# A change to a kernel

A Trainium2 kernel in raw Bass. Each change is traced through the code before it is run; then its result is given, and at the end why.

## The inputs

From the reference program:

~~~python
D_MODEL = 2048
BATCH = 1
SEQ = 256
DEPTH = 1
D_MIX = D_MODEL
C_CONV = D_MIX // 2
HEAD_DIM = 64
N_HEADS = (D_MIX - C_CONV) // HEAD_DIM
N_KV = 2
GROUP = N_HEADS // N_KV
ATTN_W = N_HEADS * HEAD_DIM
KV_W = N_KV * HEAD_DIM
CONV_WIDTH = 31
WINDOW = 128
BLOCK = 128
LN_EPS = 1e-5
NEG_INF = -1e30
DEEPNORM_ALPHA = (2 * DEPTH) ** 0.25
DEEPNORM_BETA = (8 * DEPTH) ** -0.25
SPLIT_SIZES = (C_CONV, C_CONV, C_CONV, ATTN_W, KV_W, KV_W, ATTN_W)
D_IN = sum(SPLIT_SIZES)
SPLIT_POINTS = tuple(int(p) for p in np.cumsum(SPLIT_SIZES)[:-1])
MEM_LEN = 256
EPS = 1e-6
NEG = -1e30
BIG = 1e30
NSA_HEADS = 8
NSA_KV_HEADS = 2
NSA_GROUP = NSA_HEADS // NSA_KV_HEADS
NSA_DK = 128
NSA_DV = 128
CMP_LEN = 32
CMP_STRIDE = 16
CMP_HIDDEN = 256
SEL_BLOCK = 64
SEL_TOP = 16
WINDOW_2 = 512
NSA_QBLOCK = 64
GLA_HEADS = 4
GLA_DK = 128
GLA_DV = 256
GLA_GATE_RANK = 16
GLA_GATE_NORM = 16.0
GLA_CHUNK = 64
D_MIX_2 = NSA_HEADS * NSA_DV + GLA_HEADS * GLA_DV
MEM_HEADS = 4
MEM_DH = 128
def setup_inputs(seed=0):
    out = dict(first_inputs(seed))
    for name, value in second_inputs(seed + 1).items():
        if name != "x":
            out[name + "_2"] = value
    return out
def setup_inputs(seed=0):
    import zlib
    import numpy as np
    out = dict(_drawn_inputs(seed))
    spreads = {}
    factors = {'b_in': 7.48,
     'conv_b': 6.968,
     'conv_ln_g': 2.712,
     'conv_ln_b': 8.0,
     'sinks': 8.0,
     'g_q_2': 2.92,
     'g_kc_2': 7.798,
     'g_ks_2': 5.559,
     'g_kw_2': 5.297,
     'b_gk_2': 3.714,
     'g_gla_out_2': 3.132,
     'g_cross_2': 8.0,
     'g_mem_2': 8.0,
     'g_cq_2': 8.0,
     'g_ck_2': 8.0,
     'g_ffn_2': 8.0}
    for name, (base, spread) in spreads.items():
        noise = np.random.default_rng([zlib.crc32(name.encode()), seed]).standard_normal(out[name].shape)
        drawn = base * np.exp(spread * noise) if base else spread * noise
        out[name] = jnp.asarray(drawn.astype(out[name].dtype))
    for name, factor in factors.items():
        out[name] = (out[name] * factor).astype(out[name].dtype)
    return out
~~~

## The kernel

This version passes the check below. Parts that the changes do not touch are left out, as marked.

~~~python
from contextlib import ExitStack
import concourse.bass as bass
from concourse import mybir
P = 128
ALU = mybir.AluOpType
ACT = mybir.ActivationFunctionType
F32 = mybir.dt.float32
F32R = mybir.dt.float32r
I32 = mybir.dt.int32
U8 = mybir.dt.uint8
AX_X = mybir.AxisListType.X
T = 256
# ... lines 13 to 15 left out
NG = 512
STEP = 2
CHUNK = 4
LEAD = 3
NSLOT = 4
NRAW = 4
# ... lines 22 to 43 left out
def stack_kernel(nc, a, out):
    w_in, w_out, w_in2, w_out2 = a["w_in"][0], a["w_out"][0], a["w_in_2"][0], a["w_out_2"][0]
    groups = []
    def group(name, w, col, n, kt=KT, k0=0, x0=0, opens=True, closes=True, tiles=None, starts=(True, True)):
        tiles = list(range(x0, x0 + kt)) if tiles is None else tiles
        starts = [opens and st for st in starts]
        groups.append(dict(name=name, w=w, col=col, n=n, kt=kt, k0=k0, x0=x0, opens=opens, closes=closes, tiles=tiles,
                           starts=starts, ns=kt // STEP))
    SEVEN = (0, 1, 2, 3, 4, 5, 6)
    TILES7 = tuple(range(8, 12))
    rest = [k for k in range(KT) if k not in TILES7]
    def seven_products(name, w, cols_):
        groups.append(dict(name=name, w=w, cols=cols_, n=NG, kt=0, opens=False, closes=False, ns=len(SEVEN) + 1))
    def output_groups(name, w):
        for j in range(2):
            group(f"{name}{j}first", w, NG * j, NG, kt=KT // 2, closes=False)
# ... lines 60 to 63 left out
    for j in range(2):
        group(f"cm{j}first", w_in, T * j, 512, kt=CHUNK, closes=False)
    for j in range(2):
        group(f"cm{j}", w_in, T * j, 512, kt=KT - CHUNK, k0=CHUNK, x0=CHUNK, opens=False)
    for name, col, n in (("q0", 3 * C, 512), ("q1", 3 * C + 512, 512), ("kv", 4 * C, 256),
# ... lines 69 to 71 left out
        group(name, w_in, col, n)
    output_groups("wo", w_out)
    group("mk", a["w_ck_2"][0], 0, NG)
    for name, col, n in (("ncmp", 1024, 512), ("nq0", 0, 512), ("nq1", 512, 512), ("nslc", 1536, 512),
# ... lines 76 to 78 left out
        group(name, w_in2, col, n)
# ... lines 80 to 85 left out
    PARTS = ((0, 6), (6, 5))
    for part, (g0, n) in enumerate(PARTS):
        for j in range(g0, g0 + n):
            if j >= 1:
                seven_products(f"fs{j}", a["w_gu_2"][0], (NG * j, FF + NG * j))
# ... lines 91 to 95 left out
        if part == 0:
            for j in range(4):
                group(f"fd{part}{j}", a["w_down_2"][0], NG * j, NG, kt=4 * n, k0=4 * g0)
        else:
            early, late = 4 * (n - 1), 4
            group("fd10first", a["w_down_2"][0], 0, NG, kt=early, k0=4 * g0, closes=False)
            group("fd11first", a["w_down_2"][0], NG, NG, kt=late, k0=4 * g0, closes=False)
            group("fd10", a["w_down_2"][0], 0, NG, kt=late, k0=4 * g0 + early, x0=early, opens=False)
            group("fd11", a["w_down_2"][0], NG, NG, kt=early, k0=4 * g0 + late, x0=late, opens=False)
            for j in (2, 3):
                group(f"fd{part}{j}", a["w_down_2"][0], NG * j, NG, kt=4 * n, k0=4 * g0)
    down = (("fd00", "fd01", "fd02", "fd03"), ("fd10first", "fd11first", "fd10", "fd11", "fd12", "fd13"))
    at_step = opened = 0
    G = {g["name"]: g for g in groups}
    for i, g in enumerate(groups):
        g["i"], g["s0"] = i, at_step
        at_step += g["ns"]
        if "cols" in g:
# ... lines 114 to 117 left out
        else:
            first_half = G[g["name"] + "first"]
# ... lines 120 to 125 left out
    for g in groups:
        if "cols" in g:
            g["c0"] = len(chunks)
            for col, done in zip(g["cols"], (6, 7)):
                src = g["w"].rearrange("(k p) n -> p k n", p=P)[:, TILES7[0]:TILES7[0] + CHUNK, col:col + NG]
                chunks.append(dict(src=src, n=NG, k=CHUNK, step=g["s0"], group=g, done=g["s0"] + done))
        for c in range(g["kt"] // CHUNK):
            k = g["k0"] + CHUNK * c
            if g["name"][:2] in ("fg", "fu"):
                k = g["tiles"][CHUNK * c]
            if g["w"] is w_out:
                k = (k + KT // 2) % KT
            src = g["w"].rearrange("(k p) n -> p k n", p=P)[:, k:k + CHUNK, g["col"]:g["col"] + g["n"]]
            chunks.append(dict(src=src, n=g["n"], k=CHUNK, step=g["s0"] + 2 * c, group=g, done=g["s0"] + 2 * c + 2))
            if g["name"].startswith("cm"):
                chunks[-1]["halves"] = [g["w"][:, h * C:(h + 1) * C].rearrange("(k p) n -> p k n", p=P)[
                    :, k:k + CHUNK, g["col"]:g["col"] + T] for h in range(2)]
            g.setdefault("c0", len(chunks) - 1)
            for i, (name, j) in enumerate(compress_after):
                if g["s0"] + STEP * c == G[name]["s0"] + j // STEP * STEP + 4:
                    chunks.append(dict(src=compress_src[i], n=256, k=8, step=None, group=None, direct=i))
    direct_chunks = [i for i, c in enumerate(chunks) if c["step"] is None]
    chunk_of_step, half_of_step, product_of, sums_before = {}, {}, {}, {}
    for i, c in enumerate(chunks):
        if c["step"] is not None and "cols" not in c["group"]:
            for h in range(2):
                chunk_of_step[c["step"] + h], half_of_step[c["step"] + h] = i, h
# ... lines 153 to 163 stand in the diff
    with ExitStack() as ctx:
        def sem(name):
            return ctx.enter_context(nc.semaphore(name))
        def place(name, kib, shape, dt=F32):
            return nc.alloc_sbuf_tensor_at(name, shape, dt, offset=int(kib * KIB))
# ... lines 169 to 173 left out
        raw = put("raw", 0, [P, NRAW, CHUNK * NG])
        hi = put("hi", 32, [P, NSLOT, STEP * NG], F32R)
        lo = put("lo", 48, [P, NSLOT, STEP * NG], F32R)
# ... lines 177 to 191 left out
        cols = const("cols", [P, 197])
# ... lines 193 to 207 left out
        ps_g = [[ctx.enter_context(nc.psum_tensor(f"ps_g{p}{t}", [P, NG], F32)) for t in range(TT)]
                for p in range(2)]
        ps_m = [ctx.enter_context(nc.psum_tensor(f"ps_m{i}", [P, NG], F32)) for i in range(4)]
        s_raw = [sem(f"raw_landed{i}") for i in range(NRAW)]
        s_first = [sem(f"first_k_tiles_landed{k}") for k in range(STEP)]
# ... lines 213 to 217 left out
        s_lo = sem("lo_ready")
# ... lines 219 to 236 left out
        def wait_raw(e, chunk, later=None):
            turns = 0 if later is None else plus(later, 16 * later[1] // (CHUNK // STEP * NRAW))
            in_halves = sum("halves" in ch for ch in chunks[chunk % NRAW:chunk + 1:NRAW])
            e.wait_ge(s_raw[chunk % NRAW], 16 * (chunk // NRAW + 1 + in_halves) + turns)
        def step_view(buf, s):
            n = step_cols[s]
# ... lines 243 to 250 stand in the diff
            return 2 if s + 1 in nulls else 1
        def pair_of(g):
            return g["pair"]
        def evacuated(e, g, later=None):
            e.wait_ge(s_free[pair_of(g)], TT * (g["turn"] + 1) + plus(later, TT))
        def psum_ready(e, g, later=None):
            e.wait_ge(s_used, g["s0"] + g["ns"] + plus_steps(later))
# ... lines 258 to 270 left out
        def build_pe(pe, name, src, before=None, only=None, later=None):
            u0, n = builds[name]
            turn = UNITS_GU if name.startswith("gu") else 4
            for u in (range(n) if only is None else only):
                if u0 + u >= turn:
                    pe.wait_ge(s_xl, u0 + u - turn + 1 + plus(later, UNITS_GU))
                    if before is not None:
                        before(u)
                elif before is not None:
                    before(u)
# ... lines 281 to 285 left out
        def build_act(act, name, dst, gain=None, before=None, only=None, later=None, offset=None):
            n = builds[name][1]
            for u in (range(n) if only is None else only):
                act.wait_ge(s_xt, by_pe[name] + u + 1 + plus(later, UNITS_GU))
                if before is not None:
                    before(u)
# ... lines 292 to 303 left out
        def build_dve(dve, name, dst_hi, dst_lo, gain=None, only=None, later=None):
            u0, n = builds[name]
            for u in (range(n) if only is None else only):
                dve.wait_ge(s_xh, u0 + u + 1 + plus(later, UNITS_GU))
                bank = build_bank(name, u)
                if gain is None:
                    dve.tensor_tensor(dst_lo(2 * u, 2).rearrange("p k t -> p (k t)"), bank[:],
                                      dst_hi(2 * u, 2).rearrange("p k t -> p (k t)").bitcast(F32),
                                      ALU.subtract).then_inc(s_xl, 1)
                else:
                    for k in range(2):
                        last = dve.scalar_tensor_tensor(
                            out=dst_lo(2 * u + k, 1).rearrange("p k t -> p (k t)"), in0=bank[:, k * T:(k + 1) * T],
                            scalar=gain(2 * u + k), in1=dst_hi(2 * u + k, 1).rearrange("p k t -> p (k t)").bitcast(F32),
                            op0=ALU.mult, op1=ALU.subtract)
# ... lines 319 to 329 left out
        def gemm(pe, g, j, opH, opL, before=None, later=None, used=1, each=None):
# ... lines 331 to 333 left out
            if before is not None:
                before(j)
            pe.wait_ge(s_hi, s + 1 + plus_steps(later))
            pe.wait_ge(s_lo, s + 1 + plus_steps(later))
            n = g["n"]
            for k in range(STEP):
                wh = step_view(hi, s)[:, k * n:(k + 1) * n]
                wl = step_view(lo, s)[:, k * n:(k + 1) * n]
                kk = STEP * j + k
# ... lines 343 to 346 left out
                for t in range(TT):
                    first = g["starts"][t] and here == 0
# ... lines 349 to 351 left out
                    pe.matmul(dst, xh, wh, start=first, stop=False)
# ... lines 353 to 356 left out
        def gemm_half(pe, g, j, opH, opL, t):
            s = g["s0"] + j
            pe.wait_ge(s_hi, s + 1)
            pe.wait_ge(s_lo, s + 1)
            n = g["n"]
            for k in range(STEP):
                wh = step_view(hi, s)[:, k * n:(k + 1) * n]
                wl = step_view(lo, s)[:, k * n:(k + 1) * n]
                kk = STEP * j + k
# ... lines 366 to 372 left out
        def gemm_T(pe, g, j, before=None):
# ... lines 374 to 376 left out
            if before is not None:
                before(j)
            n = g["n"]
            for k in range(STEP):
# ... lines 381 to 383 left out
                elif s > 0 and k == 0 or s == 0:
                    pe.wait_ge(s_hi, s + 1)
                    pe.wait_ge(s_lo, s + 1)
                kk = STEP * j + k
                first, final = g["opens"] and kk == 0, g["closes"] and kk == g["kt"] - 1
                kk += g["x0"]
                for ct in range(n // P):
# ... lines 391 to 393 left out
                    pe.matmul(dst, wh, aH[:, kk, :], start=first and ct % 2 == 0, stop=False)
# ... lines 395 to 397 left out
        def split_hi(act, s, later=None):
# ... lines 399 to 402 left out
                    act.wait_ge(s_first[k], 32)
                    act.copy(step_view(hi, s)[:, k * NG:(k + 1) * NG], raw_view(s)[:, k * NG:(k + 1) * NG]).then_inc(done, 1)
                return
            wait_raw(act, chunk_of_step[s], later)
            if s >= NSLOT:
# ... lines 408 to 413 stand in the diff
                return
            if s == 0:
                for k, made, done in ((0, s_first_hi, s_first_lo), (1, s_hi, s_lo)):
                    c = slice(k * NG, (k + 1) * NG)
                    dve.wait_ge(made, 1)
                    dve.tensor_tensor(step_view(lo, s)[:, c], raw_view(s)[:, c], step_view(hi, s)[:, c].bitcast(F32),
                                      ALU.subtract).then_inc(done, 1)
                return
            dve.wait_ge(s_hi, s + 1 + plus_steps(later))
            if s >= NSLOT:
                dve.wait_ge(s_used, s - NSLOT + 1 + plus_steps(later))
            dve.tensor_tensor(step_view(lo, s), raw_view(s), step_view(hi, s).bitcast(F32),
# ... lines 426 to 448 stand in the diff
            i = bias_groups.index(name)
            e.wait_ge(s_bias[i % 2], 16 * (i // 2 + 1))
            return bias[:, i % 2, :G[name]["n"]]
        q_sb = put("q_sb", 112, [P, TT, C])
        qT = put("qT", 120, [P, 8, T])
# ... lines 454 to 542 left out
        pT2 = [put(f"pT2_{i}", at, [P, 6, P]) for i, at in enumerate((200.75, 182.75))]
# ... lines 544 to 598 left out
        sg = put("sg", 160, [P, TT, NG])
        hn = put("hn", 164, [P, TT, NG])
# ... lines 601 to 607 left out
        fB = [put("fB0", 184, [P, TT, NG]), put("fB1", 197.75, [P, TT, NG])]
        fT = [put("fT0", 188, [P, 4, T]), put("fT1", 192, [P, 4, T])]
        tsH = put("tsH", 192, [P, 4, STEP, P], F32R)
        tsL = put("tsL", 196, [P, 4, STEP, P], F32R)
        ts = put("ts", 200, [P, 4, STEP, P])
# ... lines 613 to 618 stand in the diff
        s_q1 = sem("first_product_copied")
        s_q = sem("product_banks_evacuated")
        s_sg = sem("gates_through_silu")
        s_fb = sem("ffn_blocks_transposed")
        s_fw = [sem(f"ffn_blocks_stored{i}") for i in range(2)]
# ... lines 624 to 703 left out
        def _(sp):
            def load(c, src=None, later=None):
                ch = chunks[c]
                if c >= NRAW:
                    old = chunks[c - NRAW]
                    if old["step"] is None:
                        sp.wait_ge(s_direct, old["direct"] + 1)
                    else:
                        sp.wait_ge(s_lo, old["done"])
                dst = raw[:, c % NRAW, :ch["k"] * ch["n"]].rearrange("p (k n) -> p k n", k=ch["k"])
                if "halves" in ch:
                    for ks, landed in (((0, 1), s_first[0]), ((1, STEP), s_first[1]), ((STEP, CHUNK), s_raw[0])
                                       ) if c == 0 else (((0, CHUNK), s_raw[c % NRAW]),):
# ... lines 717 to 719 left out
                else:
                    sp.dma_start(dst, ch["src"] if src is None else src).then_inc(s_raw[c % NRAW], 16)
            for c, ch in enumerate(chunks[:G["fg0"]["c0"]]):
                g = ch["group"]
                if g is not None and g["name"] == "q0" and c == g["c0"]:
                    sp.dma_start(mem_rows[:], a["mem_2"][0].rearrange("(t p) d -> p t d", p=P)).then_inc(s_memr, 16)
                if g is not None and g["name"] == "nq1" and c == g["c0"]:
                    sp.wait_ge(bias_used, 4)
                    sp.dma_start(w_gk2[:], a["w_gk2_2"][0]).then_inc(s_p2, 16)
                    for i, w in enumerate(("w_ck2_2", "w_cv2_2")):
                        sp.dma_start(w_c2[:, i], a[w][0].rearrange("(k p) n -> p k n", p=P)).then_inc(s_p2, 16)
                if c in X_BEFORE:
                    q = X_BEFORE.index(c)
# ... lines 733 to 735 left out
                if g is not None and g["name"] in bias_groups and c == g["c0"]:
                    i = bias_groups.index(g["name"])
# ... lines 738 to 742 left out
                    sp.dma_start(bias[:, i % 2, :g["n"]], b[g["col"]:g["col"] + g["n"]].partition_broadcast(P)
                                 ).then_inc(s_bias[i % 2], 16)
                load(c)
                if g is not None and g["name"] in ("wo3", "mk") and c == g["c0"]:
                    i = ("wo3", "mk").index(g["name"])
# ... lines 748 to 750 left out
            for c in range(G["fg0"]["c0"], len(chunks)):
# ... lines 752 to 767 left out
        def _(pool):
# ... lines 769 to 785 left out
            def layer_two_constants():
# ... lines 787 to 799 left out
                own(pool.tensor_scalar(distc[:], distc[:], 15.5, 1.0, ALU.add, ALU.mult))
# ... lines 801 to 859 left out
                    for t in range(TT):
                        pool.dma_start(turned3[i, :, :, :, t, q, :].rearrange("b r k c -> r k b c"),
                                       fB[i][32 * q:32 * q + 32, t, :].rearrange("r (k b c) -> r k b c", k=4, b=4)
                                       ).then_inc(s_fw[i], 16)
            for i in range(2):
# ... lines 865 to 870 stand in the diff
                    for t in range(TT):
                        pool.dma_start(turned[:, :, :, t, q, :].rearrange("b r k c -> r k b c"),
                                       hb[32 * q:32 * q + 32, t, :].rearrange("r (k b c) -> r k b c", k=4, b=4)
                                       ).then_inc(s_hw, 16)
# ... lines 875 to 880 stand in the diff
        KT_AT = after_kv + 2
        pair_slot = {after_kv + 4 + 3 * u: u for u in range(HEADS // 2)}
        SM, EX, PT, PV, NM = 1, 2, 3, 5, 7
        GATE = [G["ag1"]["s0"] + 3, G["ga0"]["s0"] + 2]
        LN = G["ga1"]["s0"] + 3
# ... lines 886 to 894 left out
        def _(pe):
# ... lines 896 to 991 left out
            for g in groups[:13]:
                for j in range(g["ns"]):
# ... lines 994 to 1006 left out
                    if p - 1 in GATE:
                        h = GATE.index(p - 1)
# ... lines 1009 to 1025 left out
            def y_operand(first, second):
                return lambda k, n: first[:, k:k + n, :] if k < 8 else second[:, k - 8:k - 8 + n, :]
            for g in groups[13:19]:
# ... lines 1029 to 1048 left out
            def rows_T(srcs, ready):
                unit_begin(ready)
                for i, s in enumerate(srcs):
# ... lines 1052 to 1057 left out
            def direct(n):
# ... lines 1059 to 1065 left out
                for l in range(8):
                    q = 32 * (l % 4)
                    last = pe.matmul(ps_m[3 - i][q:q + 32, 0:T], kp[:, i, 8 * c + l],
                                     raw[:, chunk % NRAW, l * T:(l + 1) * T], start=(c == 0 and l < 4),
# ... lines 1070 to 1212 left out
            for g in groups[20:33]:
                for j in range(g["ns"]):
# ... lines 1215 to 1223 left out
                    if here in compress_after:
                        direct(compress_after.index(here))
# ... lines 1226 to 1281 left out
            def cross_T(buf, h, rows=None):
# ... lines 1283 to 1287 left out
                for i, (hh, t) in enumerate([(hh, t) for hh in (h, h + 1) for t in range(TT)]):
# ... lines 1289 to 1291 left out
            for g in groups[33:39]:
# ... lines 1293 to 1389 left out
            def product(i, j):
                g = G[f"fs{i}"]
                step = g["s0"] + j
                gate, up = [ps_g[pair_of(G[f"{side}{i}"])] for side in ("fg", "fu")]
# ... lines 1394 to 1404 left out
                if j == 2:
                    pe.wait_ge(s_tsl, 1)
                    if g["n7"] >= 1:
                        pe.wait_ge(s_q, g["n7"])
                if j == 6:
                    pe.wait_ge(s_free[pair_of(G[f"fu{i}"])], TT * G[f"fu{i}"]["turn"])
                pe.wait_ge(s_hi, step + 1)
                pe.wait_ge(s_lo, step + 1)
# ... lines 1413 to 1420 left out
                last.then_inc(s_used, steps_done(step))
# ... lines 1422 to 1430 left out
            for part, (g0, n) in enumerate(PARTS):
                for i in range(g0, g0 + n):
                    gate_up(i)
                for name in down[part]:
                    g = G[name]
                    for j in range(g["ns"] - (NSLOT if name == "fd13" else 0)):
                        gemm(pe, g, j, A(guH), A(guL),
                             (lambda j: pe.wait_ge(s_gul, g0 + (g["x0"] // STEP + j) // 2 + 1))
# ... lines 1439 to 1447 left out
        def _(act):
# ... lines 1449 to 1507 left out
            def col(c):
                return cols[:, c:c + 1]
            def squares(src, sums, scratch, count, ts=range(TT)):
                for t in ts:
                    act.activation(scratch, src[:, t, :], ACT.Square, accum_out=sums[:, t:t + 1]).then_inc(s_sqs, 1)
# ... lines 1513 to 1861 left out
            def gate_up(i, hidden=None):
# ... lines 1863 to 1866 left out
                for j in range(g["ns"]):
                    split_hi(act, g["s0"] + j + LEAD)
                    if i >= 1 and j == 2:
                        psum_ready(act, G[f"fs{i}"])
                        act.wait_ge(s_hb, i)
                        act.copy(sg[:, 0, :], ps_m[0][:]).then_inc(s_q1, 1)
# ... lines 1873 to 1880 left out
                for j in range(u["ns"]):
# ... lines 1882 to 1888 left out
                    if i == 0 and j == 3:
                        act.wait_ge(s_ts, 1)
# ... lines 1891 to 1900 left out
            for part, (g0, n) in enumerate(PARTS):
                for i in range(g0, g0 + n):
                    gate_up(i, i - 1 if i > g0 else None)
                first = G[down[part][0]]["s0"]
# ... lines 1905 to 1909 left out
        def _(dve):
            def link(ins):
                n_dve[0] += 1
                ins.then_inc(s_dve, 1)
                dve.wait_ge(s_dve, n_dve[0])
# ... lines 1915 to 1924 left out
            dve.tensor_copy(cols[:], ps_m[2][:, 0:197]).then_inc(s_colsb, 1)
# ... lines 1926 to 1941 left out
            def evac_gate(j):
# ... lines 1943 to 1945 left out
                for t in range(TT):
                    dve.tensor_tensor(stg[:, t, :], ps_g[pair_of(g)][t][:], b, ALU.add).then_inc(s_free[pair_of(g)], 1)
# ... lines 1948 to 1959 left out
            def conv(n):
                for j, k, c in conv_order[conv_at[0]:conv_at[0] + n]:
# ... lines 1962 to 1969 left out
                    if k == 0:
                        dve.tensor_scalar(cT[:, ct, :], src, w, cols[:, CB + ct:CB + ct + 1], ALU.mult,
                                          ALU.add).then_inc(s_conv, 1)
                    else:
                        dve.wait_ge(s_conv, i - 1)
                        dve.scalar_tensor_tensor(out=cT[:, ct, :], in0=src, scalar=w, in1=cT[:, ct, :],
                                                 op0=ALU.mult, op1=ALU.add).then_inc(s_conv, 1)
# ... lines 1977 to 2008 left out
            def center(h):
                dve.wait_ge(s_lns, 2)
                four = cT[:, 4 * h:4 * h + 4, :]
                dve.tensor_tensor(four, four, ps_m[0][:, 0:T].unsqueeze(1).to_broadcast([P, 4, T]),
                                  ALU.subtract).then_inc(s_lnd, 1)
            def conv_rstd():
                dve.wait_ge(s_lns, 4)
                dve.tensor_scalar(rstd_sb[:], ps_m[2][:, 0:T], LN_EPS, None, ALU.add).then_inc(s_lnv, 1)
# ... lines 2017 to 2026 left out
            def conv_lo(q):
                dve.wait_ge(s_ych, q + 1)
                dve.tensor_tensor(aL[:, 8 + 2 * q:10 + 2 * q, :], cT[:, 2 * q:2 * q + 2, :],
                                  aH[:, 8 + 2 * q:10 + 2 * q, :].bitcast(F32), ALU.subtract).then_inc(s_ycl, 1)
# ... lines 2031 to 2151 left out
            def variance(ap, n, eps=EPS):
                dve.tensor_scalar(ap, ap, 1.0 / n, eps, ALU.mult, ALU.add).then_inc(s_var, 1)
            first = G["mk"]["s0"]
# ... lines 2155 to 2157 left out
            def layer_norm_rows(c0, c1):
                for t in range(TT):
                    last = dve.scalar_tensor_tensor(out=x[:, t, c0:c1], in0=x[:, t, c0:c1], scalar=mean_ln[:, t:t + 1],
                                                    in1=ln_rows[:, 0, c0:c1], op0=ALU.subtract, op1=ALU.mult)
                link(last)
                for t in range(TT):
                    last = dve.scalar_tensor_tensor(out=x[:, t, c0:c1], in0=x[:, t, c0:c1], scalar=var_ln[:, t:t + 1],
                                                    in1=ln_rows[:, 1, c0:c1], op0=ALU.mult, op1=ALU.add)
                last.then_inc(s_xn, 1)
            def h_lo(us):
                build_dve(dve, "h", A(aH), A(aL), lambda k: cols[:, GM + k:GM + k + 1], only=us)
            layer_norm_rows(0, T)
            keep_up(first + 1)
            layer_norm_rows(T, NG)
            keep_up(first + 2)
            layer_norm_rows(NG, 2 * NG)
            keep_up(first + 3)
            h_lo([0, 1])
            keep_up(first + 5)
            layer_norm_rows(2 * NG, 3 * NG)
            keep_up(first + 6)
            h_lo([2, 3])
            keep_up(first + 8)
            layer_norm_rows(3 * NG, D)
            keep_up(first + 9)
            h_lo([4, 5])
            keep_up(first + 11)
            h_lo([6, 7])
            keep_up(G["ncmp"]["s0"] + 6)
            link(dve.tensor_scalar(colq, cols[:, GQ:GQ + 1], float(DK) ** -0.5, None, ALU.mult))
            dve.wait_ge(s_act, 4)
            link(dve.tensor_tensor(ss, ss_parts[:, 0], ss_parts[:, 1], ALU.add))
# ... lines 2190 to 2200 left out
            def head_squares(rows, scratch, sums):
                link(dve.tensor_tensor(scratch, rows, rows, ALU.mult))
                link(dve.tensor_reduce(sums, scratch, AX_X, ALU.add))
            def q_rows(i):
                evac_rows(f"nq{i}", lambda t: nq[:, t, 4 * i:4 * i + 4, :].rearrange("p h d -> p (h d)"))
                rows = nq[:, :, 4 * i:4 * i + 4, :]
                sums = ss_q[:, i].rearrange("p (t h) -> p t h", t=TT)
                p = G[f"nq{i}"]["s0"] + 8
                keep_up(p + 1)
                head_squares(rows, stg2[:].rearrange("p t (h d) -> p t h d", h=4), sums)
# ... lines 2211 to 2213 left out
                dve.tensor_tensor(rows, rows, sums.unsqueeze(3).to_broadcast([P, TT, 4, DK]),
                                  ALU.mult).then_inc(s_t2s, 1)
            def kv_rows(i, name, v_):
# ... lines 2217 to 2223 left out
                sums = ss_k[:, i].rearrange("p (t h) -> p t h", t=TT)
                head_squares(rows, stg2[:, :, T:2 * T].rearrange("p t (h d) -> p t h d", h=KVH), sums)
# ... lines 2226 to 2228 left out
                dve.tensor_tensor(rows, rows, sums.unsqueeze(3).to_broadcast([P, TT, KVH, DK]),
# ... lines 2230 to 2236 left out
            dve.tensor_reduce(fold[:], ident[:].rearrange("p (a b) -> p b a", b=32), AX_X, ALU.add)
# ... lines 2238 to 2240 left out
            for i, (src, pe0) in enumerate(((kcT, PEK), (vcT, PEV))):
                dve.wait_ge(s_t2c, i + 1)
                for h in range(2):
                    for kv in range(KVH):
                        last = dve.tensor_tensor(
                            kp[:, i, 16 * h:16 * h + 16, kv * NCMP:(kv + 1) * NCMP],
                            src[:, kv, 16 * h:16 * h + 16 * NCMP].rearrange("p (n b) -> p b n", b=16),
                            cols[:, pe0 + 16 * h:pe0 + 16 * h + 16].unsqueeze(2).to_broadcast([P, 16, NCMP]), ALU.add)
# ... lines 2249 to 2257 left out
            link(dve.tensor_reduce(ss_c, sq_c[:], AX_X, ALU.add))
# ... lines 2259 to 2269 left out
            for h in range(QH):
                last = dve.scalar_tensor_tensor(out=pc[:, :, h, 0:NCMP], in0=distc[:, :, 0:NCMP],
                                                scalar=2.0 ** -(h + 1), in1=src[:, :, h, 0:NCMP], op0=ALU.mult,
                                                op1=ALU.add)
# ... lines 2274 to 2277 left out
            dve.tensor_tensor(pcv, pcv, mxc.unsqueeze(2).to_broadcast([P, TT * QH, NCMP]), ALU.subtract).then_inc(s_csm, 1)
            keep_up(G["nwin"]["s0"] + 6)
            dve.wait_ge(s_cexp, 1)
            link(dve.tensor_reduce(denc, pcv, AX_X, ALU.add))
# ... lines 2282 to 2295 left out
            def softmax2(u):
# ... lines 2297 to 2300 left out
                link(dve.scalar_tensor_tensor(out=sS2[:, u % 2, :], in0=dist2[:], scalar=2.0 ** -(h + 1),
                                              in1=ps_m[2][:, 0:3 * P], op0=ALU.mult, op1=ALU.add))
# ... lines 2303 to 2314 left out
            def normalize2(u):
# ... lines 2316 to 2321 left out
                for t in range(TT):
                    last = dve.scalar_tensor_tensor(out=yn[:, t, h, :], in0=ps_m[1 + 2 * (u % 2)][:, t * DK:(t + 1) * DK],
                                                    scalar=rden2[:, u, t:t + 1], in1=yn[:, t, h, :], op0=ALU.mult,
                                                    op1=ALU.add)
# ... lines 2326 to 2333 left out
            for t in range(TT):
                dve.scalar_tensor_tensor(out=gates[:, t, :], in0=ps_g[pair_of(g)][t][:, 0:24], scalar=r2[:, t:t + 1],
                                         in1=bgate[:], op0=ALU.mult, op1=ALU.add)
# ... lines 2337 to 2351 left out
            for i in range(4, 31):
# ... lines 2353 to 2356 left out
                if i == 28:
                    dve.wait_ge(s_z, 3)
                    link(dve.scalar_tensor_tensor(out=gz[:], in0=gz[:], scalar=0.0, in1=QK[1][:], op0=ALU.min, op1=ALU.subtract))
                if i in (29, 30):
                    for h in (2 * i - 58, 2 * i - 57):
                        last = dve.tensor_tensor_scan(gb[:, h, :], ones[:], gz[:, h * T:(h + 1) * T], 0.0, ALU.mult, ALU.add)
# ... lines 2363 to 2384 left out
            def level_diff(i):
# ... lines 2386 to 2389 left out
                dve.tensor_tensor(e_[:, :, 0, :], ref, b_[:, :, 0, :], ALU.subtract)
                dve.tensor_tensor(e_[:, :, 1, :], b_[:, :, 1, :], ref, ALU.subtract).then_inc(s_gE, 1)
# ... lines 2392 to 2446 left out
            def y2_lo(us):
                build_dve(dve, "y2", y2_hi_at, y2_lo_at,
                          lambda k: cols[:, GNS:GNS + 1] if k < 8 else cols[:, GGL + k % 2:GGL + k % 2 + 1], only=us)
# ... lines 2450 to 2476 left out
            def residual(name, later=None):
# ... lines 2478 to 2480 left out
                for t in range(TT):
                    c = x[:, t, bass.ds(j * NG + plus(later, 2 * NG), NG)]
                    dve.tensor_tensor(c, c, ps_g[pair_of(g)][t][:], ALU.add).then_inc(s_free[pair_of(g)], 1)
            def hq_lo(u):
                build_dve(dve, "hq", A(aH), A(aL), lambda k: cols[:, GC + k:GC + k + 1], only=[u])
# ... lines 2486 to 2527 left out
            link(dve.tensor_scalar(colcq, cols[:, GCQ:GCQ + 1], float(DK) ** -0.5, None, ALU.mult))
# ... lines 2529 to 2561 left out
            def oc_lo(u):
                dve.wait_ge(s_och, u + 1)
                dve.tensor_tensor(ocL[:, u, :], head_bank(u)[:, T:], ocH[:, u, :].bitcast(F32), ALU.subtract
# ... lines 2565 to 2574 left out
            def hf_lo(us):
                build_dve(dve, "hf", A(aH), A(aL), lambda k: cols[:, GF + k:GF + k + 1], only=us)
            def turned_lo(i):
                dve.wait_ge(s_fh, i + 1)
                for k in range(8 + 4 * i, 12 + 4 * i):
                    last = dve.scalar_tensor_tensor(out=aL[:, k, :], in0=fT[i][:, k - 8 - 4 * i, :],
                                                    scalar=cols[:, GF + k:GF + k + 1], in1=aH[:, k, :].bitcast(F32),
                                                    op0=ALU.mult, op1=ALU.subtract)
# ... lines 2583 to 2599 left out
                dve.reciprocal(ss_x3, ss_x3).then_inc(s_ffs, 1)
                dve.wait_ge(s_ffs, 1)
            def token_sums():
                for k in range(CHUNK):
                    last = dve.tensor_scalar(fT[0][:, k, :], fT[0][:, k, :], cols[:, GF + 8 + k:GF + 9 + k], None, ALU.mult)
# ... lines 2605 to 2614 stand in the diff
                                  tsH[:].rearrange("p s k t -> p (s k t)").bitcast(F32), ALU.subtract).then_inc(s_tsl, 1)
            def product_banks(i):
# ... lines 2617 to 2624 stand in the diff
                for t in range(TT):
                    dve.tensor_tensor(sg[:, t, :], sg[:, t, :], ps_g[pair_of(g)][t][:], ALU.add).then_inc(s_free[pair_of(g)], 1)
            def ups(i):
                g = G[f"fu{i}"]
                psum_ready(dve, g)
                if i == 0:
                    evacuated(dve, G["fg0"])
                for t in range(TT):
                    if i == 0:
                        last = dve.scalar_tensor_tensor(out=hn[:, t, :], in0=ps_g[pair_of(g)][t][:], scalar=ss_x3[:, t:t + 1],
                                                        in1=sg[:, t, :], op0=ALU.mult, op1=ALU.mult)
                    else:
                        last = dve.tensor_tensor(hn[:, t, :], hn[:, t, :], ps_g[pair_of(g)][t][:], ALU.add)
                    last.then_inc(s_free[pair_of(g)], 1)
            def hidden_rows(i):
                evacuated(dve, G[f"fu{i}"])
                if i >= 1:
                    dve.wait_ge(s_sg, G[f"fs{i}"]["n7"] + 1)
                    for t in range(TT):
                        last = dve.scalar_tensor_tensor(out=hn[:, t, :], in0=hn[:, t, :], scalar=ss_x3[:, t:t + 1],
                                                        in1=sg[:, t, :], op0=ALU.mult, op1=ALU.mult)
                    link(last)
            def hidden_squares():
                for t in range(TT):
                    last = dve.transpose(hb[:, t, :], hn[:, t, :])
                last.then_inc(s_hb, 1)
            def gate_up(i, hidden=None):
                g, u = G[f"fg{i}"], G[f"fu{i}"]
                if i >= 1:
                    for j in range(G[f"fs{i}"]["ns"]):
                        keep_up(G[f"fs{i}"]["s0"] + j)
# ... lines 2656 to 2671 left out
                for j in range(u["ns"]):
# ... lines 2673 to 2677 left out
                    if i == 0 and j == 4:
                        token_sums_lo()
                    if j == 4 and hidden is not None:
                        hidden_lo(hidden, A(guH, 4 * (hidden - g0)), A(guL, 4 * (hidden - g0)))
                    if i + 1 < g0 + n:
# ... lines 2683 to 2690 stand in the diff
                    last = dve.tensor_tensor(dst(2 * h, 2).rearrange("p k t -> p (k t)"),
                                             hnT[:, 2 * h:2 * h + 2, :].rearrange("p k t -> p (k t)"),
                                             src_hi(2 * h, 2).rearrange("p k t -> p (k t)").bitcast(F32), ALU.subtract)
                last.then_inc(s_gul, 1)
            for part, (g0, n) in enumerate(PARTS):
                for i in range(g0, g0 + n):
                    gate_up(i, i - 1 if i > g0 else None)
                first = G[down[part][0]]["s0"]
                ups(g0 + n - 1)
                hidden_rows(g0 + n - 1)
                hidden_squares()
                keep_up(first + 6)
                hidden_lo(g0 + n - 1, A(guH, 4 * (n - 1)), A(guL, 4 * (n - 1)))
                for i in range(4):
                    g = G[f"fd{part}{i}"]
                    end = g["s0"] + g["ns"]
                    if g["name"] == "fd03":
                        for p in range(end - 5, end - 1):
                            keep_up(p)
                            sums_for(PARTS[1][0], p)
                    keep_up(end - 1)
                    if g["name"] == "fd03":
                        sums_for(PARTS[1][0], end - 1)
                    if g["name"] != "fd13":
                        residual(f"fd{part}{i}")
            for t in range(TT):
# ... lines 2717 to 2720 left out
                for h in range(2):
                    c = slice(3 * NG + h * T, 3 * NG + (h + 1) * T)
                    dve.tensor_tensor(x[:, t, c], x[:, t, c], ps_g[pair_of(g)][t][:, h * T:(h + 1) * T], ALU.add
# ... lines 2724 to 2744 left out
~~~

## The check

Each version is built for the chip and then run in the instruction-level simulator with its race detector on. The run must end, and the outputs must be finite and agree with the reference within bounds. A version can fail by a data race, a semaphore race, a deadlock, NaN or inf, wrong values, a read of memory that it has not written, or a refusal by the build. The simulator fills memory that was never written with NaN and refuses most reads of bytes that still belong to an earlier tile.

## Change 1, to the kernel above

~~~diff
--- before.py
+++ after.py
@@ -153,11 +153,11 @@
     nulls = []
     for n, g in enumerate([g for g in groups if "cols" in g]):
         g["n7"] = n
-        for j, (col, half, sums) in enumerate(((0, 0, 0), (0, 1, 0), (0, 0, 1), (1, 0, 2), (0, 0, 3), (0, 1, 4), (1, 1, 0))):
+        for j, (col, half, sums) in enumerate(((0, 0, 0), (0, 1, 0), (1, 0, 0), (1, 0, 0), (1, 0, 1), (0, 1, 2), (1, 1, 0))):
             step = g["s0"] + j
             chunk_of_step[step], half_of_step[step], product_of[step] = g["c0"] + col, half, (g, j)
             if sums:
-                sums_before[step] = 4 * n + sums
+                sums_before[step] = 2 * n + sums
         nulls.append(g["s0"] + len(SEVEN))
     n_steps = at_step
     step_cols = [g["n"] for g in groups for _ in range(g["ns"])]
@@ -243,8 +243,8 @@
             return buf[:, s % NSLOT, :STEP * n]
         def raw_view(s):
             c, n = chunk_of_step[s], step_cols[s]
-            if s in product_of and product_of[s][1] in (2, 4):
-                return (ws1 if product_of[s][1] == 2 else ws2)[:]
+            if s in product_of and product_of[s][1] in (3, 4):
+                return (ws1 if product_of[s][1] == 3 else ws2)[:]
             half = half_of_step[s] * STEP * n
             return raw[:, c % NRAW, half:half + STEP * n]
         def steps_done(s):
@@ -408,6 +408,10 @@
                 act.wait_ge(s_used, s - NSLOT + 1 + plus_steps(later))
             if s in sums_before:
                 act.wait_ge(s_sums, sums_before[s])
+            if s in product_of and product_of[s][1] == 2:
+                act.wait_ge(s_t1, 16 * (product_of[s][0]["n7"] + 1))
+            if s in product_of and product_of[s][1] == 3:
+                act.wait_ge(s_t3, 32 * (product_of[s][0]["n7"] + 1))
             act.copy(step_view(hi, s), raw_view(s)).then_inc(s_hi, steps_done(s))
         def split_lo(dve, s, later=None):
             if s >= n_steps or s in nulls:
@@ -426,23 +430,18 @@
                               ALU.subtract).then_inc(s_lo, steps_done(s))
         def weight_sum(dve, i, t):
             g = G[f"fs{i}"]
-            b, n = g["s0"], 4 * g["n7"]
-            b11, b21, b12, b22 = [raw[:, (g["c0"] + col) % NRAW, h * STEP * NG:(h + 1) * STEP * NG]
-                                  for col in range(2) for h in range(2)]
+            b, n = g["s0"], 2 * g["n7"]
+            b11, b21, t1, b22 = [raw[:, (g["c0"] + col) % NRAW, h * STEP * NG:(h + 1) * STEP * NG]
+                                 for col in range(2) for h in range(2)]
             if t == 0:
-                wait_raw(dve, g["c0"])
                 wait_raw(dve, g["c0"] + 1)
-                dve.tensor_tensor(ws1[:], b12, b11, ALU.subtract).then_inc(s_sums, 1)
+                dve.wait_ge(s_t1, 16 * (g["n7"] + 1))
+                dve.wait_ge(s_tsl, 1)
+                dve.tensor_tensor(ws2[:], b22, t1, ALU.add).then_inc(s_sums, 1)
             if t == 1:
-                dve.tensor_tensor(b12, b22, b12, ALU.subtract).then_inc(s_sums, 1)
-            if t == 2:
+                dve.wait_ge(s_lo, b + 2)
                 dve.wait_ge(s_sums, n + 1)
-                dve.wait_ge(s_tsl, 1)
-                dve.tensor_tensor(ws2[:], b22, ws1[:], ALU.subtract).then_inc(s_sums, 1)
-            if t == 3:
-                dve.wait_ge(s_lo, b + 2)
-                dve.wait_ge(s_sums, n + 3)
-                dve.tensor_tensor(b21, b21, ws2[:], ALU.subtract).then_inc(s_sums, 1)
+                dve.tensor_tensor(b21, b21, ws2[:], ALU.add).then_inc(s_sums, 1)
         bias_groups = ["kv", "ag0", "ag1", "wo0", "wo1", "wo2", "wo3"]
         bias_used = sem("output_bias_added")
         def bias_slot(e, name):
@@ -613,6 +612,8 @@
         ws1 = put("ws1", small_at["bias"], [P, STEP * NG])
         ws2 = put("ws2", 200, [P, STEP * NG])
         s_sums = sem("weight_sums_made")
+        s_t1 = sem("first_weight_sum_landed")
+        s_t3 = sem("third_weight_sum_landed")
         s_ts = sem("token_sums_made")
         s_tsh = sem("token_sums_hi")
         s_tsl = sem("token_sums_lo")
@@ -865,6 +866,24 @@
                 pool.wait_ge(s_fw[i], 16 * 4 * TT)
                 pool.dma_start(fT[i][:].rearrange("p k t -> p (k t)"),
                                turned3[i].rearrange("b r k t a c -> (b r) (k t a c)")).then_inc(s_fr[i], 16)
+            def landed_sums(g):
+                n, c = g["n7"], g["c0"] + 1
+                gate, up = [g["w"].rearrange("(k p) n -> p k n", p=P)[:, TILES7[0]:TILES7[0] + CHUNK, col:col + NG]
+                            for col in g["cols"]]
+                third = ws1[:].rearrange("p (k n) -> p k n", k=STEP)
+                first = raw[:, c % NRAW, 0:STEP * NG].rearrange("p (k n) -> p k n", k=STEP)
+                if n == 0:
+                    pool.wait_ge(s_ts, 1)
+                else:
+                    pool.wait_ge(s_lo, sevens[n - 1]["s0"] + 4)
+                pool.dma_start(third, up[:, 0:STEP]).then_inc(s_t3, 16)
+                pool.wait_ge(s_t3, 32 * n + 16)
+                pool.dma_start(third, up[:, STEP:CHUNK], accum_op=ALU.add).then_inc(s_t3, 16)
+                wait_raw(pool, c)
+                pool.dma_start(first, gate[:, 0:STEP], accum_op=ALU.add).then_inc(s_t1, 16)
+            sevens = [g for g in groups if "cols" in g]
+            ends = [g0 + n - 1 for g0, n in PARTS]
+            landed_sums(G["fs1"])
             for i in range(FF // NG):
                 pool.wait_ge(s_hb, i + 1)
                 for q in range(4):
@@ -875,6 +894,10 @@
                 pool.wait_ge(s_hw, 16 * 4 * TT * (i + 1))
                 pool.dma_start(hnT[:].rearrange("p k t -> p (k t)"), turned.rearrange("b r k t a c -> (b r) (k t a c)")
                                ).then_inc(s_hr, 16)
+                if i in ends[:1]:
+                    landed_sums(G[f"fs{i + 1}"])
+                if i + 1 not in ends and i not in ends:
+                    landed_sums(G[f"fs{i + 2}"])
         WINDOW_CONSTS = 7
         POOL_CONSTS = 19
         after_kv = G["kv"]["s0"] + 8
@@ -2605,10 +2628,10 @@
                 link(last)
                 x11, x12, x21, x22 = [fT[0][:, STEP * h:STEP * (h + 1), t * P:(t + 1) * P] for t in range(TT)
                                       for h in range(2)]
-                link(dve.tensor_tensor(ts[:, 0], x21, x22, ALU.add))
+                link(dve.tensor_tensor(ts[:, 0], x21, x22, ALU.subtract))
                 dve.tensor_tensor(ts[:, 2], x11, x21, ALU.subtract)
                 link(dve.tensor_tensor(ts[:, 1], ts[:, 0], x11, ALU.subtract))
-                dve.tensor_tensor(ts[:, 3], x12, ts[:, 1], ALU.subtract).then_inc(s_ts, 1)
+                dve.tensor_tensor(ts[:, 3], x12, ts[:, 1], ALU.add).then_inc(s_ts, 1)
             def token_sums_lo():
                 dve.wait_ge(s_tsh, 1)
                 dve.tensor_tensor(tsL[:].rearrange("p s k t -> p (s k t)"), ts[:].rearrange("p s k t -> p (s k t)"),
@@ -2617,8 +2640,8 @@
                 dve.wait_ge(s_q1, G[f"fs{i}"]["n7"] + 1)
                 link(dve.tensor_tensor(hn[:, 0, :], sg[:, 0, :], ps_m[2][:], ALU.add))
                 link(dve.tensor_tensor(sg[:, 1, :], hn[:, 0, :], ps_m[3][:], ALU.add))
-                dve.tensor_tensor(hn[:, 0, :], hn[:, 0, :], ps_m[1][:], ALU.add)
-                dve.tensor_tensor(hn[:, 1, :], sg[:, 1, :], ps_m[1][:], ALU.add).then_inc(s_q, 1)
+                dve.tensor_tensor(hn[:, 0, :], ps_m[1][:], hn[:, 0, :], ALU.subtract)
+                dve.tensor_tensor(hn[:, 1, :], ps_m[1][:], sg[:, 1, :], ALU.subtract).then_inc(s_q, 1)
             def gate_rows(i):
                 g = G[f"fg{i}"]
                 psum_ready(dve, g)
@@ -2683,8 +2706,8 @@
                         sums_for(i + 1, u["s0"] + j)
             def sums_for(i, p):
                 before = G[f"fs{i}"]["s0"] - p
-                if before in (5, 4, 3, 1):
-                    weight_sum(dve, i, (5, 4, 3, 1).index(before))
+                if before in (2, 1):
+                    weight_sum(dve, i, (2, 1).index(before))
             def hidden_lo(i, src_hi, dst, later=None):
                 dve.wait_ge(s_guh, i + 1 + plus(later, 1))
                 for h in range(2):
~~~

### Trace

1. The hunks in order.
 - Product table: steps become b11, b21, (1,0), (1,0), (1,0), b21, b22. Steps 4 and 5 wait on sums 1 and 2, counted two per group instead of four.
 - `raw_view`: steps 3 and 4 read ws1 and ws2 (before, steps 2 and 4).
 - `split_hi`: step 2 waits on s_t1 and step 3 on s_t3.
 - `weight_sum`: two DVE sums instead of four, touching ws2 and raw.
 - New semaphores s_t1 and s_t3.
 - Pool: new `landed_sums`, called once before the hidden-block loop and conditionally inside it. It writes ws1 and half 0 of raw chunk c0+1 by DMA.
 - `token_sums` and `product_banks`: signs.
 - `sums_for`: called 2 and 1 steps before the group.

2. Are the new signs consistent? The weight operands are T1 = b12+b11 (step 2), T3 = b12+b22 (step 3), T2 = b22+T1 (step 4) and T4 = b21+T2 (step 5), then b22. The token sums are S1 = x21-x22, S3 = x11-x21, S2 = S1-x11 and S4 = x12+S2. Relative to the old scheme this negates x12, x22, b12 and b21. C11 and C21 keep their sign; C12 and C22 flip.
 The old T1 product and the old S4 product flip too, so C12 = M5 - (M1+M6) + M3 and C22 = M5 - (M1+M6+M7). The new lines give `ps_m[1] - hn` and `ps_m[1] - sg[:, 1]`, and `ups` adds the fu bank, M3 included. The algebra holds, given banks 0, 2, 3 and 1 hold M1, M6, M7 and M5, as the old sums imply. Each changed `product_banks` instruction reads one PSUM tensor and one SBUF tensor, which VectorE allows.

3. Can b21 be overwritten too early? `dve.wait_ge(s_lo, b + 2)` means steps b and b+1 have been split, so plain b21 has been read. It runs at p = b-1, after `keep_up` there has reached step b+2 with LEAD = 3. `dve.wait_ge(s_sums, n + 1)` covers the read of ws2. The split of step b+5 then waits for 2n+2. Those lines order it.

4. Does ws2 collide with ts, both at 200 KiB? `dve.wait_ge(s_tsl, 1)` stays ahead of the ws2 write. For fs1 it runs at fu0 step ns-2 = 6, while `token_sums_lo` runs at j == 4 of the same loop, so the wait can be met.

5. ws1 under DMA. The first DMA raises s_t3 to 32n+16, and `pool.wait_ge(s_t3, 32 * n + 16)` precedes the accumulate, as the Trainium skill's DMA page requires for two DMAs on the same bytes. ACT's step 3 waits for 32(n+1), a full count. Reuse for n ≥ 1 waits for `sevens[n - 1]["s0"] + 4`, so the previous step 3 has had its lo split, which itself follows hi. For n = 0 the guard is `pool.wait_ge(s_ts, 1)`; some of the earlier users of the bias region are in lines left out.

6. T1 in raw. The pool does `wait_raw(pool, c)`, then accumulates gate into half 0 of chunk c0+1. Readers are the ACT split of step 2 (waits on s_t1), the DVE split (waits on s_hi) and `weight_sum` t = 0 (waits on s_t1). b22 is the other half and is untouched. An accumulating DMA belongs to the Pool queue by the skill's DMA page, and this one is issued there without a cast.

7. Now the supply side: does every fs group get its `landed_sums`? PARTS = ((0, 6), (6, 5)), so `ends` = [5, 10]. The loop has FF // NG = 11 trips, matching the eleven blocks of PARTS. The groups needing sums are fs1 to fs10, with n7 = 0 to 9. By hand:
 - Before the loop: fs1.
 - i = 0: 1 and 0 are not in ends, so fs2. i = 1: fs3. i = 2: fs4. i = 3: fs5.
 - i = 4: i+1 = 5 is in ends, so nothing.
 - i = 5: `i in ends[:1]` gives fs6. The second condition fails because `i not in ends` is false, so fs7 is not issued.
 - i = 6: 7 and 6 are not in ends, so fs8. i = 7: fs9. i = 8: fs10.
 - i = 9: i+1 = 10 is in ends, so nothing. i = 10: nothing.
 The issued set is fs1 to fs6, fs8, fs9 and fs10: nine calls for ten groups. fs7 has none.

8. Could fs7 be served elsewhere? `landed_sums` is defined immediately before the loop, and the printed text runs from it to the end of the loop and on to `WINDOW_CONSTS` outside the engine function. s_t1 is incremented only in `landed_sums`. Its final value is 16*9 = 144, whereas fs10 alone demands 16*10 = 160. The total can never be met.

9. Where does it stop first? Part 1 starts with gate_up(6). In its fu6 loop, `sums_for(7, ...)` at 2 steps before fs7 calls `weight_sum(dve, 7, 0)`, with n7 = 6, and waits for s_t1 ≥ 112. The calls for fs1 to fs6 give 96. The pool then stands at i = 6 in `pool.wait_ge(s_hb, 7)`. Can that wait be met beforehand?
 s_hb is incremented by `hidden_squares`, and block 6 needs `hidden_rows(6)`, which waits for the evacuation of fu6. That follows `ups(6)` and its `psum_ready` on all fu6 steps. DVE blocks two steps before the end of fu6, in its own queue order, so the seventh s_hb increment lies behind the stuck wait.
 Hence DVE waits for s_t1 from the pool, and the pool waits for s_hb from DVE. ACT meets the same missing 112 at the hi split of step 2 of fs7, and PE starves.

10. Does the earlier stretch hang too? For fs1, DVE produces s_ts before the pool needs it, and chunk c0+1 loads once chunk c0-3 (in fu0) is split, early in fu0. For fs2 to fs5 the pool is released by s_hb for block i, which gate_up(i+1) needs before its own product copy (`act.wait_ge(s_hb, i)`), ahead of the sums at the end of fu{i+1}. For fs6, s_hb = 6 comes after part 0's gate-ups, and the sums are wanted during fd03. These run through.

11. Weighing. The hazards on b21 and ws2 and the DMA accumulates close on printed waits, and the signs close given the banks in step 2; the first landing in the bias region rests on left-out lines. The skipped fs7 is independent of schedule: the s_t1 total is 144 against a demand of 160, and DVE and Pool block on each other in fu6. The forecast is a run that stops making progress just before the seventh product group, a deadlock.

Verdict before the run: it deadlocks (chance of passing: 3 in 100).

### Result

The version deadlocked.

~~~text
DeadlockException: Deadlock detected!
simulate(): machine quiescent with 6 timeline(s) still parked — deadlock:
  Core 0: PL waits for DVE, DVE waits for PL.
  Core 0: PL is stuck at I-1136 (DMACopy, kernel.py:891): hidden_blocks_transposed (Sem160) is 6 and must be >= 7. DVE I-16806 (StreamTranspose, kernel.py:2672) would add 1, but comes 30 instructions after I-16762, where DVE is stuck; 4 more instructions would add to it.
  Core 0: DVE is stuck at I-16762 (EventSemaphore, just before kernel.py:440): first_weight_sum_landed (Sem166) is 96 and must be >= 112. PL I-1151 (DMACopy, kernel.py:883) would add 16, but comes 11 instructions after I-1136, where PL is stuck; 2 more instructions would add to it.
  Core 0: ACT is stuck at I-13158 (TensorCopy, kernel.py:415): first_weight_sum_landed (Sem166) is 96 and must be >= 112. PL I-1151 (DMACopy, kernel.py:883) would add 16, but comes 11 instructions after I-1136, where PL is stuck; 2 more instructions would add to it.
  Core 0: SP is stuck at I-700 (DMACopy, kernel.py:722): lo_ready (Sem111) is 474 and must be >= 478. DVE I-16766 (TensorTensor, kernel.py:429) would add 1, but comes 3 instructions after I-16762, where DVE is stuck; 113 more instructions would add to it.
  Core 0: PE is stuck at I-9604 (EventSemaphore, just before kernel.py:1441): hi_ready (Sem110) is 474 and must be >= 475. ACT I-13158 (TensorCopy, kernel.py:415) would add 1, but ACT is stuck at it; 113 more instructions would add to it.
~~~

## Trying a fix

Steps 7 and 9 found it: `i not in ends` drops fs7 at i = 5. PL's six landings leave `first_weight_sum_landed` at 96, below DVE's and ACT's 112, while PL awaits `hidden_blocks_transposed` 7. Only `ends[1:]` needs excluding, so fs7 follows fs6 before trip 6.

~~~diff
--- before.py
+++ after.py
@@ -897,5 +897,5 @@
                 if i in ends[:1]:
                     landed_sums(G[f"fs{i + 1}"])
-                if i + 1 not in ends and i not in ends:
+                if i + 1 not in ends and i not in ends[1:]:
                     landed_sums(G[f"fs{i + 2}"])
         WINDOW_CONSTS = 7
~~~

Trip 5 now issues fs6, then fs7, giving ten calls in order and `s_t1` 160 at the end; trip 10 stays excluded. Before fs7, Pool waits for fs6's step 3 split and for the fs7 chunk, whose load follows an early fu6 chunk; neither needs block 6. Reuse of ws1 stays guarded. The left-out product code and the final numbers, which the deadlock hid, are the remaining risk. Chance of passing: 87 in 100.

The patched version passed the check.

The run confirms that trip 5 can issue `fs7` after `fs6` without a new deadlock, and that the signs and the guards pass together in the simulator; the patched version was not run on a chip. The patch cures the fault, adds no wait beyond those in the missing call, and gives up no part of the change. The forecast's "an early fu6 chunk" rested on left-out lines. The printed lines show no second place to mend.

## Why change 1 failed

The rule comes from the code: a counting wait needs that many increments, and none of them may stand behind a wait that depends on it. Before the change DVE made all four weight sums in its own queue, at the steps where `sums_for` called for them, so no other engine's loop had to supply a group. A chip would hang too (not run): the program has no call for fs7, and the next increment of `s_t1`, fs8's, stands in Pool's queue behind the wait for `s_hb` 7, which DVE cannot meet while it waits for 112.

The trace in hindsight. The forecast was right, by the real cause. Step 7 decided it by running the loop over all eleven trips; steps 8 and 9 added the total and the Pool–DVE cycle, which the message prints. Step 9's place for block 6's `ups` and `hidden_rows`, after the stuck wait, rested on left-out lines; the message confirms that the transpose lies behind it. Step 2's bank assignment was inferred from the old sums, and step 5 left the first landing in the bias region open. The patched version keeps those lines and passed, which settles both for the simulator only.

To carry over. When per-group work moves to another engine's loop with look-ahead and special cases at part boundaries, list which trip serves each group and compare the total increments with the largest wait. Then check that each serving trip comes before any wait that depends on its group.
